# A change to a kernel

A Trainium2 kernel in raw Bass. Each change is traced through the code before it is run; then its result is given, and at the end why.

## The inputs

From the reference program:

~~~python
D_MODEL = 1024
BATCH = 1
SEQ = 512
DEPTH = 2
CHUNK = 64
Q_BLOCK = 128
D_MIX = D_MODEL
N_GROUPS = 4
GROUP_WIDTH = D_MIX // N_GROUPS
HEAD_DIM = 64
GROUP_HEADS = GROUP_WIDTH // HEAD_DIM
MLA_Q_LORA = D_MODEL // 4
MLA_KV_LORA = D_MODEL // 8
MLA_NOPE = HEAD_DIM
MLA_ROPE = HEAD_DIM // 2
MLA_V = HEAD_DIM
ROPE_BASE = 10000.0
DIFF_QK = HEAD_DIM // 2
IDX_HEADS = 8
IDX_DIM = 32
TOPK_MAX = 256
CONV_WIDTH = 3
NUM_BUCKETS = 32
MAX_DISTANCE = 128
N_BIAS_HEADS = 2 * GROUP_HEADS + GROUP_HEADS
NORM_EPS = 1e-6
NEG = -1e30
IN_COLS = sum(w for _, w in IN_SPLITS)
DEPTH_2 = 1
MIX_WIDTH = D_MODEL
N_HEADS = MIX_WIDTH // HEAD_DIM
N_HEADS_B = N_HEADS // 4
N_HEADS_A = N_HEADS - N_HEADS_B
WIDTH_A = N_HEADS_A * HEAD_DIM
WIDTH_B = N_HEADS_B * HEAD_DIM
DILATED_PATTERNS = ((128, 1), (512, 4), (2048, 16))
DIL_BLOCK = 128
MOBA_BLOCK = 256
MOBA_TOPK = 3
MOBA_QCHUNK = 64
N_MEM = 256
CROSS_HEADS = 4
CROSS_HEAD_DIM = D_MODEL // CROSS_HEADS
REL_BUCKETS = 32
def setup_inputs(seed=0):
    out = dict(first_inputs(seed))
    for name, value in second_inputs(seed + 1).items():
        if name != "x":
            out[name + "_2"] = value
    return out
def setup_inputs(seed=0):
    import zlib
    import numpy as np
    out = dict(_drawn_inputs(seed))
    spreads = {}
    factors = {'mla_qa_g': 8.0,
     'mla_kva_g': 7.48,
     'g_out_b_2': 3.321,
     'g_cross_2': 8.0,
     'g_mem_2': 8.0,
     'g_ffn2_2': 3.751}
    for name, (base, spread) in spreads.items():
        noise = np.random.default_rng([zlib.crc32(name.encode()), seed]).standard_normal(out[name].shape)
        drawn = base * np.exp(spread * noise) if base else spread * noise
        out[name] = __import__('jax').numpy.asarray(drawn.astype(out[name].dtype))
    for name, factor in factors.items():
        out[name] = (out[name] * factor).astype(out[name].dtype)
    return out
~~~

## The kernel

This version passes the check below. Parts that the changes do not touch are left out, as marked.

~~~python
from contextlib import ExitStack
import numpy as np
import concourse.bass as bass
from concourse import mybir
P = 128
S = 512
D = 1024
KC = D // P
NT = S // P
NQB = S // P
DEPTH = 2
CHUNK = 64
# ... lines 13 to 16 left out
HD = 64
# ... lines 18 to 20 left out
RING = 4
SLOT = 8 * P
LAYER_SLOTS = 44
FFN_SLOTS = 2 * FC + 3 * KC
FFN1_AT = DEPTH * LAYER_SLOTS
PAIR_AT = FFN1_AT + FFN_SLOTS
# ... lines 27 to 30 left out
ARENA = 27304
# ... lines 32 to 39 left out
WARM = 8
X_ORDER = (1, 2, 3, 0, 4, 5, 6, 7)
# ... lines 42 to 48 stand in the diff
           "VN1", "VT2", "DB1", "VT3", "SQ0", "VN2", "SK0", "SQ1", "VN3", "SK1", "SS0", "DC0", "SR0", "DC1", "SR1",
           "GT4", "GT5", "DH0", "DH1", "GT6", "GT7")
JOBS = ("QI0", "QI1", "KR", "CQ0", "CQ1", "CKV", "BQ0", "BK0", "VT0") + tuple(n for n in FILLERS if n[:2] not in ("VN", "UK", "UV")) \
    + tuple(f"OUT{c}" for c in range(KC))
JOB = {name: n for n, name in enumerate(JOBS)}
J_OUT, LAYER_JOBS = JOB["OUT0"], len(JOBS)
LATENTS = ("CQ0", "CQ1", "CKV")
# ... lines 56 to 62 stand in the diff
POOL_LOWS = len(LAYER_POOL)
FFN_JOBS = 2 * FC + KC
FFN1_JOB = PRE_JOBS + DEPTH * LAYER_JOBS
MIX_WINDOWS = (
    ("Q1", "K1", "VT1"),
# ... lines 68 to 77 left out
MIX_GUESTS = {"Q1": {2: "VN0", 4: "MT0"}, "K1": {4: "MT1"}, "VT1": {4: "MT2"}, "Q2": {1: "MT3", 3: "VN1"},
              "K2": {0: "MSUM"}, "Q3": {1: "VN2", 4: "MROOT"}, "Q4": {1: "VN3"},
              "Q5": {1: "VN4"}, "Q6": {1: "VN5"}, "Q7": {1: "VN6"}, "KV8": {1: "VN7"}}
MIX_ORDER = ["Q0", "K0", "VT0"] + [part for names in MIX_WINDOWS for name in names
                                   for part in (*dict.fromkeys(MIX_GUESTS.get(name, {}).values()), name)] \
# ... lines 83 to 168 left out
def fill_plan():
    pieces = []
    for name in FILLERS:
        if name in SLOT_OF:
            pieces += [(name, k, 0.68) for k in range(KC)]
        else:
            pieces.append((name, 0, {"UQ": 2.9, "UK": 0.5, "UV": 0.5, "VN": 0.5, "SS": 1.0, "SR": 1.0}[name[:2]]))
    plan, at = [], 0
# ... lines 177 to 193 left out
assert END["UV1"] < 2 and END["VN0"] < 4 < END["VN1"] < B_STEPS and END["VN2"] >= B_STEPS - 1
# ... lines 195 to 197 left out
for _fills in PLAN:
    _at = [n for n, (name, k) in enumerate(_fills) if 2 * (n + 1) <= len(_fills)]
    EARLY.append([_fills[n][0] for n in _at if _fills[n][0] not in [name for name, k in _fills[n + 1:]] and _fills[n][0][:2] != "DH"])
    FIRST.append([_fills[n][0] for n in _at if 7 * (n + 1) <= 3 * len(_fills) and _fills[n][0] not in [name for name, k in _fills[n + 1:]]
                  and _fills[n][0] in PREP and _fills[n][0][:2] != "UV"])
assert END["VN0"] < 3 and END["VN1"] < END["VT3"] and END["UQ2"] + 4 < B_STEPS and END["SK0"] < C_STEP and END["SK1"] < C_STEP + 4
# ... lines 204 to 211 left out
ROPE_STEPS, ROPE_OUT = (5, 6, 7), (8, 9, 10, 11)
assert END["UQ0"] < ROPE_STEPS[0] and ROPE_STEPS[-1] < ROPE_OUT[0] and ROPE_OUT[-1] < B_STEPS
# ... lines 214 to 220 stand in the diff
Y_ORDER = sorted(range(KC), key=lambda c: (Y_HIGH[c], c))
assert Y_ORDER.index(2) < Y_ORDER.index(3) < Y_ORDER.index(6) < Y_ORDER.index(7) and max(Y_HIGH.values()) < LAST_STEP
# ... lines 223 to 226 left out
def mix_plan():
    plan = [[] for _ in range(MIX_FILLED)]
    for w, names in enumerate(MIX_WINDOWS):
        pieces = []
        for name in names:
            guests, seen = MIX_GUESTS.get(name, {}), []
# ... lines 233 to 282 left out
def rounded(ap):
    return ap.bitcast(F32R)
def build(nc, x, wstream, params, gains, tab1, tab2, hot1, hot2, rope, ident_in, mem, lines1, lines2, out):
    ctx = ExitStack()
    with ctx:
# ... lines 288 to 293 left out
        def over(name, of, shape, word=0):
            return nc.alloc_sbuf_tensor_at(name, shape, F32, offset=place[of] + 4 * word)
        def sem(name):
            return ctx.enter_context(nc.semaphore(name))
        def bank(name):
            return ctx.enter_context(nc.psum_tensor(name, [P, S], F32))
        proj = [bank("proj0"), bank("proj1")]
# ... lines 301 to 303 left out
        ring = sb("ring", [P, RING, SLOT])
        wlo = over("wlo", "ring", [P, RING, SLOT])
# ... lines 306 to 314 left out
        ones = over("ones", "filled", [P, P])
# ... lines 316 to 320 left out
        factors = over("factors", "tmp", [P, 2, S]), over("factors2", "tanh", [P, 2, S])
        sqg = [tanh[:, 0, :], tanh[:, 1, :], pT[:, 1, :], tmp[:, 0, :], tmp[:, 1, :]]
        sq_last = pT[:, 0, :]
        arena = sb("arena", [P, ARENA])
# ... lines 325 to 334 left out
        at = [0]
        def view(*shape):
            n = int(np.prod(shape))
            v = arena[:, at[0]:at[0] + n]
# ... lines 339 to 344 left out
        idx_lo = over("idx_lo", "arena", [P, 3, S], at[0])
        qidxT, kidxT, widx = view(2, S), view(S), view(NT, 8)
        vstage = qidxT
        idx_hi = over("idx_hi", "arena", [P, 3, S], at[0])
        yhi = over("yhi", "arena", [P, KC, S], at[0])
        qA_lo, kA_lo = over("qA_lo", "arena", [P, 4, S], at[0]), over("kA_lo", "arena", [P, 4, S], at[0] + 4 * S)
        qA, kA, krope = view(4, S), view(4, S), view(2, S)
        ropes = view(2, S)
        bq_hi, bk_hi = over("bq_hi", "yT", [P, 2, S], 4 * S), over("bk_hi", "yT", [P, 2, S], 6 * S)
        bq_lo, bk_lo, cq_lo, ck_lo = (over(name, "arena", [P, 2, S], at[0] + 2 * S * n)
                                      for n, name in enumerate(("bq_lo", "bk_lo", "cq_lo", "ck_lo")))
# ... lines 356 to 363 stand in the diff
        index = view(NQB - 1, S)
        relu = dBC
        qA_hi = over("qA_hi0", "arena", [P, 2, S], at[0]), over("qA_hi1", "yT", [P, 2, S], 4 * S)
        kA_hi = over("kA_hi0", "arena", [P, 2, S], at[0] + 2 * S), over("kA_hi1", "yT", [P, 2, S], 6 * S)
# ... lines 368 to 375 left out
        at[0] = 0
        xnat = view(NT, D)
        at[0] = at_v
        linebuf, hotbuf, tabbuf = view(FW), view(FW), view(N_B1 + N_B2)
        at[0] = 0
        yhi2 = over("yhi2", "arena", [P, KC, S], at[0])
        bias2 = view(N_B2 + 1, S)
        qlo2, klo2 = over("qlo2", "arena", [P, 2, S], at[0]), over("klo2", "arena", [P, 2, S], at[0] + 2 * S)
# ... lines 384 to 386 left out
        memhi = over("memhi", "arena", [P, KC, MEM], at[0] + 2 * D)
        memlo = over("memlo", "arena", [P, KC, MEM], at[0] + 2 * D + KC * MEM)
# ... lines 389 to 392 left out
        qhi2, khi2 = over("qhi2", "arena", [P, 2, S], at[0]), over("khi2", "arena", [P, 2, S], at[0] + 2 * S)
        cqT2 = view(KC, S)
        cq_hi2, ck_hi2 = over("cq_hi2", "arena", [P, KC, S], at2 + 2 * D), over("ck_hi2", "arena", [P, KC, MEM], (N_B2 + 1) * S)
        cq_lo2, ck_lo2 = over("cq_lo2", "arena", [P, KC, S], at[0] - KC * S), over("ck_lo2", "arena", [P, KC, MEM], at2 + 6 * D)
        at[0] = at2
# ... lines 398 to 400 left out
        inner_hi = over("inner_hi", "arena", [P, FC, S], inner_at)
        inner_lo = over("inner_lo", "arena", [P, FC, S], inner_at + FC * S)
        wload = [sem(f"wload{s}") for s in range(RING)]
# ... lines 404 to 436 left out
        krope_moved, krope_step, kA_ready = sem("krope_moved"), sem("krope_step"), sem("kA_ready")
        latsq_ready, latsq_added = sem("latsq_ready"), sem("latsq_added")
        latsum_done, latent_ready = sem("latsum_done"), sem("latent_ready")
        rope_step, qrope_swapped, qrope_ready, qA_ready = sem("rope_step"), sem("qrope_swapped"), sem("qrope_ready"), sem("qA_ready")
        up_done, up_out, uq_loaded = sem("up_done"), sem("up_out"), sem("uq_loaded")
# ... lines 442 to 449 left out
        UP_BANK = {"UK0": turned[0], "UK1": turned[1], "UV0": opsum[1], "UV1": opsum[0]}
# ... lines 451 to 498 left out
        def bank_of(L, name):
            return layer_job(L, name) % 2
# ... lines 501 to 529 left out
        block = ctx.enter_context(nc.Block())
        @block.sync
        def _(sp):
            def load_x(eng, piece, tok):
                cols = slice(piece * S, (piece + 1) * S)
                eng.dma_start(xnat[:, tok, cols], x[tok * P:(tok + 1) * P, cols]).then_inc(x_loaded[piece][tok], 16)
            def load_w0(half, loaded):
                cols = slice(half * SLOT // 2, (half + 1) * SLOT // 2)
                sp.dma_start(ring[:, 0, cols], wstream[TAKE_FROM[0]][:, cols]).then_inc(loaded, 16)
# ... lines 539 to 545 left out
            sp.dma_start(ring[:, 1, :], wstream[TAKE_FROM[1]]).then_inc(wload[1], 16)
# ... lines 547 to 552 left out
            for s in range(2, RING):
                sp.dma_start(ring[:, s, :], wstream[TAKE_FROM[s]]).then_inc(wload[s], 16)
# ... lines 555 to 566 left out
            def load_queries(n, s):
# ... lines 568 to 570 left out
                for k in range(2):
                    for a in range(2):
                        sp.dma_start(nope[:, a, k, :, :], src[:, 2 * a:2 * a + 2, k, 0:HD]).then_inc(uq_loaded if a or k else wload[s], 16)
                for k in range(2):
                    sp.dma_start(ropes_of[:, k, :, :], src[:, :, k, HD:HD + 32]).then_inc(uq_loaded, 16)
            def load(n, s):
                src = wstream[n] if isinstance(n, int) else wstream[bass.ds(n, 1)].rearrange("a p n -> p (a n)")
                sp.dma_start(ring[:, s, :], src).then_inc(wload[s], 16)
            for L in range(DEPTH):
                for i in range(LAYER_SLOTS):
# ... lines 581 to 585 left out
                    sp.wait_ge(job_done, layer_job(L, JOBS[SLOT_JOB[i]]) + 1)
                    if i == SLOT_OF["UK"]:
                        sp.wait_ge(up_done, L * 4 + 2)
                    if i == SLOT_OF["UV"]:
                        sp.wait_ge(up_done, L * 4 + 4)
# ... lines 591 to 599 left out
            def load_v(n):
                u, block = (stream_of(n) - PAIR_AT - 4 * KC) % 2, stream_of(n) // 2 * 2
                assert (PAIR_AT + 4 * KC) % 2 == 0
                src = bass.AP(wstream.tensor, block * P * SLOT + u * 4 * P, [[SLOT, P], [P * SLOT, 2], [1, 4 * P]])
                sp.dma_start(ring[:, n % RING, :].rearrange("p (b n) -> p b n", b=2), src).then_inc(wload[n % RING], 16)
# ... lines 605 to 635 left out
        def _(pool):
# ... lines 637 to 648 left out
            def low_half(s, h, half):
                cols = slice(half * SLOT // 2, (half + 1) * SLOT // 2)
# ... lines 651 to 668 left out
            for half, loaded in enumerate((w0_loaded, wload[0])):
                pool.wait_ge(loaded, 16)
                for q in (2 * half, 2 * half + 1):
                    cols = slice(q * SLOT // 4, (q + 1) * SLOT // 4)
                    pool.tensor_copy(rounded(whi[:, 0, cols]), ring[:, 0, cols]).then_inc(w0_hi if q < 3 else hi_ready, 1)
                cols = slice(half * SLOT // 2, (half + 1) * SLOT // 2)
# ... lines 675 to 681 left out
            pool.wait_ge(wload[1], 16)
            for half in range(2):
                cols = slice(half * SLOT // 2, (half + 1) * SLOT // 2)
                last_copy = pool.tensor_copy(rounded(whi[:, 1, cols]), ring[:, 1, cols])
# ... lines 686 to 695 left out
            def layer(L):
                def prepare_after(name):
                    for i in PREP.get(name, ()):
# ... lines 699 to 702 left out
                rows = slice(HD, HD + 32)
                prepare_after("QI1")
                prepare_after("KR")
                after_low(SLOT_OF["CQ1"])
# ... lines 707 to 711 left out
                prepare_after("CQ0")
                prepare_after("CQ1")
                pool.wait_ge(latsq_ready, L * 3 + 2)
                pool.tensor_tensor(sq[:, 0, :], sq[:, 0, :], sq[:, 1, :], ALU.add).then_inc(latsq_added, 1)
                prepare_after("CKV")
                prepare_after("BQ0")
# ... lines 718 to 721 left out
                prepare_after("VT0")
                if L == 0:
# ... lines 724 to 732 stand in the diff
                        pool.tensor_tensor(qswap, qswap, ropes[:, 1, :], ALU.mult).then_inc(rope_step, 1)
                    elif part == 1:
# ... lines 735 to 738 left out
                def low_b(name):
# ... lines 740 to 742 left out
                    pool.tensor_tensor(rounded(lo[:, pair, :]), src[:, pair, :], hi[:, pair, :], ALU.subtract).then_inc(b_ready, 1)
                    pool.wait_ge(b_ready, L * 4 + (n + 1))
                def low_c(name):
                    src, hi, lo = C_PARTS[name]
                    n, pair = C_NAMES.index(name), int(name[2])
                    pool.wait_ge(chi_ready, L * 4 + (n + 1))
# ... lines 749 to 755 stand in the diff
                    pool.tensor_tensor(rounded(lo[0:96, h, :]), src[0:96, h, :], hi[h // 2][0:96, h % 2, :], ALU.subtract).then_inc(kA_ready, 1)
                def c_bias(a):
# ... lines 758 to 764 left out
                    pool.tensor_tensor(cbias[:, n % 4, 0:width(qb)], index[:, qb - 1, 0:width(qb)],
                                       rising(bias1[:, 8 + 2 * pair + h, :], width(qb)), ALU.add).then_inc(cbias_ready, 1)
# ... lines 767 to 772 stand in the diff
                            low_c(name)
                        if name == "SS0":
# ... lines 775 to 778 left out
                    for which, h in A_LOW.get(s, ()):
# ... lines 780 to 841 left out
        def _(pe):
# ... lines 843 to 846 left out
            def turn_x(piece, tok):
                pe.wait_ge(x_loaded[piece][tok], 16)
# ... lines 849 to 876 left out
            def norm_spread(r):
                pe.wait_ge(spread_ready, r + 1)
                spread_parts(turned[1], factors[0]).then_inc(spread_done, 1)
            def products(b, s, h, blocks, hi, lo, rhs, first=True, last=True, there=None):
                for n, k in enumerate(blocks):
                    if there is not None:
                        there(k)
                    cols = slice(k % 8 * P, (k % 8 + 1) * P)
# ... lines 885 to 922 left out
            def second_job(b):
                pe.wait_ge(hi_ready, 2)
                for k in range(KC + LOW_LAG1):
# ... lines 926 to 934 left out
                    if k >= LOW_LAG1:
                        n = k - LOW_LAG1
                        mm = pe.matmul(b, rounded(wlo[:, 1, n * P:(n + 1) * P]), rounded(hhi[:, n, :]), start=False,
# ... lines 938 to 945 left out
            for L in range(DEPTH):
                def bank_free(name):
                    pe.wait_ge(job_free[bank_of(L, name)], uses(L, name))
# ... lines 949 to 957 left out
                def in_chunk(name, k, there=None):
                    i = SLOT_OF[name]
# ... lines 960 to 964 left out
                    mm = products(proj[bank_of(L, name)][:, :], i % RING, half_of(i), [k], hhi, hlo, chunk_of,
# ... lines 966 to 971 left out
                def raw_slot(name):
                    i = SLOT_OF[name]
                    pe.wait_ge(wload[i % RING], L * (16 * LAYER_SLOTS // RING) + 16 * (i // RING + 1))
                    return ring[:, i % RING, :]
# ... lines 976 to 982 stand in the diff
                        pe.wait_ge(o_free[n - 2], L * 3 + 1)
                    if n == 2:
# ... lines 985 to 1000 left out
                if L == 0:
                    first_job(proj[bank_of(L, "QI0")][:, :])
                    second_job(proj[bank_of(L, "QI1")][:, :])
                else:
                    in_job("QI0", h_there)
                    in_job("QI1", spread_there)
# ... lines 1007 to 1010 left out
                in_job("KR")
                in_job("CQ0", turn_w)
# ... lines 1013 to 1038 left out
                for k in range(KC):
                    in_chunk("VT0", k)
                    if k == 2:
                        pe.wait_ge(spread_ready, L * LAYER_ROOTS + (R_LATENT + 1))
# ... lines 1043 to 1064 stand in the diff
                    bank_free("SS0")
                    for pair in range(2):
# ... lines 1067 to 1069 left out
                def subln_spread(pair):
                    b = proj[bank_of(L, f"SR{pair}")]
# ... lines 1072 to 1079 left out
                def fill(name, k):
                    kind = name[:2]
                    if name in SLOT_OF:
# ... lines 1083 to 1085 left out
                    elif kind == "UQ":
                        up_q(int(name[2]))
                    elif kind == "UK":
                        up_k(int(name[2]))
                    elif kind == "UV":
# ... lines 1091 to 1095 left out
                def scores(s):
# ... lines 1097 to 1102 left out
                        pe.wait_ge(min_ready, L * LAYER_SM + 2 * s)
                    if s == B_STEPS // 2:
# ... lines 1105 to 1120 stand in the diff
                            for u in range(4):
                                branch, pair, qb, h, m = UNITS[2 * s + u]
# ... lines 1123 to 1128 left out
                    def parts(t, b, q_part, k_part, first, last):
                        branch, pair, qb, h, m = UNITS[2 * t + b]
                        q, W = slice(qb * P, (qb + 1) * P), width(qb)
                        rows = slice(HD * h + 32 * m, HD * h + 32 * m + 32) if branch == "B" else slice(HD * h, HD * h + HD)
# ... lines 1133 to 1137 left out
                    if branch == "A":
                        for b in range(2):
                            hh, q, W = 2 * pair + b, slice(qb * P, (qb + 1) * P), width(qb)
# ... lines 1141 to 1145 left out
                    else:
                        (q_hi, q_lo), (k_hi, k_lo) = ((bq_hi, bq_lo), (bk_hi, bk_lo)) if branch == "B" else ((cq_hi, cq_lo), (ck_hi, ck_lo))
# ... lines 1148 to 1233 left out
            def spread_there(r):
                def there(k):
                    if r != R_FIRST and k == SPREAD_CHUNK:
                        norm_spread(r)
                    if r == R_FIRST and k == SPREAD_CHUNK + 1:
                        pe.wait_ge(first_ready, 1)
                        spread_parts(turned[1], factors[0]).then_inc(spread_done, 1)
                    if r == R_FIRST and k == SPREAD_CHUNK + 2:
                        pe.wait_ge(spread_ready, R_FIRST + 1)
                        spread_parts(turned[0], factors[1]).then_inc(R1_ready, 1)
# ... lines 1244 to 1284 left out
            def kv_chunk(name, k):
# ... lines 1286 to 1293 left out
                if n < KC:
                    cols = slice(k * P, (k + 1) * P)
# ... lines 1296 to 1298 left out
                else:
                    u, t = n % 2, k // 4
                    kk, tok = 4 * u + k % 4, slice(t * P, (t + 1) * P)
# ... lines 1302 to 1450 left out
            spread_parts(turned[0], factors[0]).then_inc(heads_spread, 1)
            late_lows(MIX_JOB["OUT1"], MIXOUT_AT + 1, 3)
            pe.wait_ge(spread_ready, R_HEADS + 1)
            spread_parts(turned[1], factors[1]).then_inc(spread_done, 1)
# ... lines 1455 to 1532 left out
        def _(act):
            def load_x(piece, tok):
                cols = slice(piece * S, (piece + 1) * S)
                act.dma_start(xnat[:, tok, cols], x[tok * P:(tok + 1) * P, cols]).then_inc(x_loaded[piece][tok], 16)
# ... lines 1537 to 1543 left out
            def square_x(tok, half):
                act.wait_ge(x_loaded[half][tok], 16)
                act.activation((prob, pT)[half][:, tok, :], xnat[:, tok, half * S:(half + 1) * S], ACT.Square,
                               accum_out=ms[:, NT * half + tok:NT * half + tok + 1]).then_inc(xsq_ready, 1)
# ... lines 1548 to 1553 left out
            def high(src, dst, ready, scale=1.0):
                act.activation(rounded(dst), src, ACT.Copy, scale=scale).then_inc(ready, 1)
# ... lines 1556 to 1562 left out
            def make_high2(n, half=None):
                if half != 1:
                    act.wait_ge(wload[n % RING], 16 * (n // RING + 1))
# ... lines 1566 to 1598 left out
            for L in range(DEPTH):
# ... lines 1600 to 1602 left out
                def prepare_after(name):
                    for i in PREP.get(name, ()):
                        act.wait_ge(wload[i % RING], L * (16 * LAYER_SLOTS // RING) + 16 * (i // RING + 1))
                        act.wait_ge(job_done, layer_job(L, JOBS[SLOT_JOB[half_before(i)]]) + 1)
                        if i == SLOT_OF["KR"]:
                            at = SLOT_OF["KI"]
                            act.wait_ge(wload[at], L * (16 * LAYER_SLOTS // RING) + 16)
# ... lines 1610 to 1614 left out
                if L > 0:
                    act.wait_ge(wload[1], L * (16 * LAYER_SLOTS // RING) + 16)
                    act.wait_ge(job_done, layer_job(L, "QI0"))
# ... lines 1618 to 1625 left out
                for n, name in enumerate(("QI0", "QI1")):
# ... lines 1627 to 1629 left out
                    high(qidxT[:, n, :], idx_hi[:, n, :], idx_hi_ready)
# ... lines 1631 to 1635 left out
                prepare_after("KR")
# ... lines 1637 to 1640 left out
                high(kidxT, idx_hi[:, 2, :], idx_hi_ready)
                wait_out(act, L, "KR")
# ... lines 1643 to 1645 left out
                prepare_after("CQ0")
                def square_latent(n):
                    wait_out(act, L, LATENTS[n])
                    act.activation(sq[:, n, :], cqn[:, n, :] if n < 2 else ckvn, ACT.Square).then_inc(latsq_ready, 1)
                def high_b(name):
                    wait_out(act, L, name)
                    high(B_PARTS[name][0][:, int(name[2]), :], B_PARTS[name][1][:, int(name[2]), :], bhi_ready)
                def high_c(name):
                    wait_out(act, L, name)
                    high(C_PARTS[name][0][:, int(name[2]), :], C_PARTS[name][1][:, int(name[2]), :], chi_ready)
# ... lines 1656 to 1668 left out
                act.activation(lam[:, 2:4], lam[:, 0:2], ACT.Exp).then_inc(lam_exp, 1)
                def copy_v(n):
# ... lines 1671 to 1676 stand in the diff
                    src = take(name)
                    if n == 0:
                        act.activation(qrope, src[:, :], ACT.Copy, scale=-(96 ** -0.5)).then_inc(job_free[bank_of(L, name)], 1)
                    else:
                        act.activation(qA[0:HD, 2 * n - 2, :], src[0:HD, :], ACT.Copy, scale=-(96 ** -0.5))
                        act.activation(qA[0:HD, 2 * n - 1, :], src[HD:P, :], ACT.Copy, scale=-(96 ** -0.5))\
                            .then_inc(job_free[bank_of(L, name)], 1)
                def copy_rope(h):
                    act.wait_ge(qrope_ready, L + 1)
                    act.activation(qA[HD:HD + 32, h, :], qrope[32 * h:32 * h + 32, :], ACT.Copy).then_inc(qA_ready, 1)
# ... lines 1687 to 1694 stand in the diff
                        act.wait_ge(qA_ready, L * LAYER_QA + 4)
                        src, dst = qA[0:96, heads, :], qA_hi[pair][0:96, :, :]
                    high(src, dst, up_out if (which, pair) == ("K", 0) else qA_ready)
                def copy_up_k(pair):
                    act.wait_ge(up_done, L * 4 + (pair + 1))
                    act.activation(kA[0:HD, 2 * pair, :], UP_BANK[f"UK{pair}"][0:HD, :], ACT.Copy)
                    act.activation(kA[0:HD, 2 * pair + 1, :], UP_BANK[f"UK{pair}"][HD:P, :], ACT.Copy).then_inc(up_out, 1)
                def copy_up_v(half):
                    act.wait_ge(up_done, L * 4 + (half + 3))
                    act.activation(vA[:, 2 * half:2 * half + 2, :], UP_BANK[f"UV{half}"][:, :].rearrange("p (t c) -> p t c", c=256), ACT.Copy)\
                        .then_inc(up_out, 1)
# ... lines 1706 to 1720 left out
                def high_y(c):
# ... lines 1722 to 1727 left out
                    high(yT[:, c, :], yhi[:, c, :], y_hi)
                def after_jobs(s):
                    for name in sorted(ENDED[s], key=lambda name: name[:2] != "VN"):
                        if name[:2] == "UQ":
# ... lines 1732 to 1734 left out
                        if name[:2] != "UV" and name not in FIRST[s]:
# ... lines 1736 to 1740 left out
                for s in range(LAST_STEP):
# ... lines 1742 to 1750 left out
                    for name in ENDED[s] if s < FILL_STEPS else ():
                        if name[:2] == "UK":
                            copy_up_k(int(name[2]))
                        elif name[:2] == "UV":
                            copy_up_v(int(name[2]))
                            if name in PREP:
                                prepare_after(name)
                    if s < STEPS:
# ... lines 1759 to 1764 stand in the diff
                    if 1 <= s <= FILL_STEPS:
                        for name in ENDED[s - 1]:
# ... lines 1767 to 1797 left out
            act.wait_ge(wload[1], 16 * (FFN1_AT // RING + 1))
            act.wait_ge(job_done, FFN1_JOB)
            make_high(1, 1)
            def ffn(j0, n0, f, norm):
# ... lines 1802 to 1815 left out
                def prepare_up(i, s):
                    act.wait_ge(wload[(s + 2) % RING], i * 16 + 16 * ((n0 + s + 2) // RING + 1))
# ... lines 1818 to 1984 left out
        def _(dve):
            def make_low(s, h, count):
                dve.wait_ge(hi_ready, count)
                dve.tensor_tensor(rounded(wlo[:, s, :]), ring[:, s, :], whi[:, h, :], ALU.subtract).then_inc(lo_ready, 1)
# ... lines 1989 to 1994 left out
            def low_y(count, c, high=yhi2):
                dve.wait_ge(y_hi, count)
                dve.tensor_tensor(rounded(ylo[:, c, :]), yT[:, c, :], high[:, c, :], ALU.subtract).then_inc(y_ready, 1)
# ... lines 1998 to 2010 left out
            def split_factors(r, n):
# ... lines 2012 to 2014 left out
                dve.tensor_tensor(ms[:, 0:n], ms[:, 0:n], ms[:, 2 * NT:2 * NT + n], ALU.subtract).then_inc(split_step, 1)
# ... lines 2016 to 2052 left out
            for n, c in enumerate(X_ORDER):
                dve.wait_ge(hh_ready, n + 1)
                dve.scalar_tensor_tensor(rounded(hlo[:, c, :]), xT[:, 0, :] if c == 0 else x_bank[c][:, :],
                                         par[:, P_NORM + c:P_NORM + c + 1], hhi[:, c, :],
                                         ALU.mult, ALU.subtract).then_inc(h_ready, 1)
# ... lines 2058 to 2068 left out
            for L in range(DEPTH):
# ... lines 2070 to 2076 left out
                def out_of(name, dst, scale=1.0):
                    scaled(dst, take(name)[:, :], R[:, :], scale).then_inc(job_free[bank_of(L, name)], 1)
# ... lines 2079 to 2088 left out
                def low_idx(n):
                    src = qidxT[:, n, :] if n < 2 else kidxT
                    dve.wait_ge(idx_hi_ready, L * 3 + (n + 1))
                    dve.tensor_tensor(rounded(idx_lo[:, n, :]), src, idx_hi[:, n, :], ALU.subtract).then_inc(idx_lo_ready, 1)
# ... lines 2093 to 2102 left out
                scaled(krope[HD + 32:P, 1, :], src[HD + 32:P, :], R[HD + 32:P, :]).then_inc(job_free[bank_of(L, "KR")], 1)
# ... lines 2104 to 2143 left out
                dve.tensor_tensor(lam[:, 4:5], lam[:, 3:4], lam[:, 2:3], ALU.subtract).then_inc(lam_ready, 1)
                dve.tensor_tensor(lam[:, 6:7], par[:, P_SUBLN:P_SUBLN + 1], par[:, P_LCOMP:P_LCOMP + 1], ALU.mult).then_inc(lam_ready, 1)
                dve.wait_ge(lam_ready, L * 3 + 2)
                dve.tensor_tensor(lam[:, 5:6], lam[:, 4:5], par[:, P_LINIT:P_LINIT + 1], ALU.subtract).then_inc(lam_ready, 1)
# ... lines 2148 to 2151 left out
                for n, name in enumerate(B_NAMES[:2]):
                    src, hi, lo = B_PARTS[name]
                    dve.wait_ge(bhi_ready, L * 4 + (n + 1))
                    dve.tensor_tensor(rounded(lo[:, 0, :]), src[:, 0, :], hi[:, 0, :], ALU.subtract).then_inc(b_ready, 1)
                dve.wait_ge(spread_done, L * 2 + 2)
                for c in range(3):
                    t = cqn[:, c, :] if c < 2 else ckvn
                    dve.scalar_tensor_tensor(t, t, par[:, P_QA + c:P_QA + c + 1], turned[1 - c // 2][:, :], ALU.mult, ALU.mult)\
                        .then_inc(latent_ready, 1)
# ... lines 2161 to 2166 stand in the diff
                        dve.tensor_scalar(index[:, qb - 1, 0:width(qb)], index[:, qb - 1, 0:width(qb)], TAKEN / 2, NEG,
                                          ALU.is_gt, ALU.mult).then_inc(mask_ready, 1)
# ... lines 2169 to 2199 left out
                def o_out(o):
                    branch, pair = "BAC"[o // 2], o % 2
# ... lines 2202 to 2208 stand in the diff
                        dve.wait_ge(gate_ready, L * 8 + (c + 1))
                        dve.tensor_tensor(yT[:, c, :], opsum[pair][:, :], yT[:, c, :], ALU.mult).then_inc(o_free[pair], 1)
# ... lines 2211 to 2234 left out
                def subln_mean():
# ... lines 2236 to 2238 left out
                    dve.scalar_tensor_tensor(ms[:, :], src[:, 0:4 * NT], 1.0 / HD, beps, ALU.mult, ALU.add)\
                        .then_inc(job_free[bank_of(L, "SS0")], 1)
                def subln_out(pair):
                    name = f"SR{pair}"
                    dve.scalar_tensor_tensor(oB[:, pair, :], oB[:, pair, :], lam[:, 6:7], take(name)[:, :],
                                             ALU.mult, ALU.mult).then_inc(job_free[bank_of(L, name)], 1)
# ... lines 2245 to 2315 left out
            def ffn(j0, n0, f, next_norm):
                s0 = split_no(n0)
                def up_jobs(i, first=False):
                    for s in range(2):
# ... lines 2320 to 2326 left out
                        scaled(tmp[:, s, :], proj[j % 2][:, :], R[:, :]).then_inc(job_free[j % 2], 1)
# ... lines 2328 to 2347 left out
                def low_inner(c, s):
# ... lines 2349 to 2351 left out
                    dve.tensor_tensor(rounded(at(inner_lo)), tmp[:, s, :], at(inner_hi), ALU.subtract).then_inc(inner_ready, 1)
# ... lines 2353 to 2410 left out
            def low_qk(name):
                which, n = "QK".index(name[0]), int(name[1:])
                dve.wait_ge(qkhi_ready, 2 * n + which + 1)
                dve.tensor_tensor(rounded((qlo2, klo2)[which][:, n % 2, :]), (qT2, kT2)[which][:, n % 2, :],
                                  (qhi2, khi2)[which][:, n % 2, :], ALU.subtract).then_inc(qk_ready, 1)
# ... lines 2416 to 2418 left out
            def low_heads(p):
                c = PAIR_ORDER[p]
                dve.wait_ge(y_hi, KC * DEPTH + p - GROUP_B + 1)
                dve.scalar_tensor_tensor(rounded(ylo[:, c, :]), yT[:, c, :], gain_of(G_OUT)(c), yhi2[:, c, :],
                                         ALU.mult, ALU.subtract).then_inc(y_ready, 1)
# ... lines 2424 to 2501 left out
            def residual_heads(c):
                j = MIX_JOB[f"OUT{c}"]
                dve.wait_ge(job_done, j + 1)
                dve.tensor_tensor(tmp[:, c % 2, :], proj[j % 2][:, :], R[:, :], ALU.mult).then_inc(out_step, 1)
# ... lines 2506 to 2518 left out
            for half in range(2):
                dve.wait_ge(ckhi_ready, half + 1)
                dve.tensor_tensor(rounded(ck_lo2[:, 4 * half:4 * half + 4, :]), ckT2[:, 4 * half:4 * half + 4, :],
                                  ck_hi2[:, 4 * half:4 * half + 4, :], ALU.subtract).then_inc(ck_ready, 1)
            dve.wait_ge(R_ready, DEPTH + 4)
            def after_cq(c):
                j = MIX_JOB[f"CQ{c}"]
                dve.wait_ge(job_done, j + 1)
                scaled(cqT2[:, c, :], proj[j % 2][:, :], R[:, :], -1.0 / 16).then_inc(job_free[j % 2], 1)
# ... lines 2528 to 2530 left out
                dve.tensor_tensor(rounded(cq_lo2[:, c, :]), cqT2[:, c, :], cq_hi2[:, c, :], ALU.subtract).then_inc(cq_ready, 1)
# ... lines 2532 to 2578 left out
    both = _blocks(gu).reshape(2, FC, P, SLOT).transpose(1, 0, 2, 3).reshape(2 * FC, P, SLOT)
    d = _pad(_blocks(down), 3 * SLOT).reshape(KC, P, 3, SLOT).transpose(0, 2, 1, 3).reshape(3 * KC, P, SLOT)
    return [both, d]
def _layer_slots(w_in, w_uq, w_ukv, w_out):
# ... lines 2583 to 2585 left out
    p, at = {}, 0
# ... lines 2587 to 2591 left out
    cols = [p["c_qidx"]] + [p["c_kidx"]] * 4 + [_pad(p["c_widx"], HD), kr, swap]
# ... lines 2593 to 2672 left out
~~~

## The check

Each version is built for the chip and then run in the instruction-level simulator with its race detector on. The run must end, and the outputs must be finite and agree with the reference within bounds. A version can fail by a data race, a semaphore race, a deadlock, NaN or inf, wrong values, a read of memory that it has not written, or a refusal by the build. The simulator fills memory that was never written with NaN and refuses most reads of bytes that still belong to an earlier tile.

## Change 1, to the kernel above

~~~diff
--- before.py
+++ after.py
@@ -42,7 +42,7 @@
 STREAM = ("QI0", "QI1", "KI", "KR", "CQ0", "CQ1", "CKV", "BQ0", "BQ1", "BK0", "BK1", "SQ0", "SQ1", "SK0", "SK1",
           "VT0", "VT1", "VT2", "VT3", "GT0", "GT1", "GT2", "GT3", "UQ", "UK", "UV", "GT4", "GT5", "GT6", "GT7",
           "DB0", "DB1", "DC0", "DC1", "DH0", "DH1") + tuple(f"OUT{c}" for c in range(KC))
-TAKE = ("QI0", "QI1", "KR", "KI", "CQ0", "CQ1", "CKV", "BQ0", "BK0", "VT0", "BQ1", "BK1", "UK", "UV", "VT1", "UQ",
+TAKE = ("QI0", "QI1", "KR", "KI", "CQ0", "CQ1", "CKV", "BQ0", "BK0", "VT0", "BQ1", "UK", "UV", "BK1", "VT1", "UQ",
         "GT0", "GT1", "GT2", "GT3", "DB0", "VT2", "DB1", "VT3", "SQ0", "SK0", "SQ1", "SK1", "DC0", "DC1",
         "GT4", "GT5", "DH0", "DH1", "GT6", "GT7") + tuple(f"OUT{c}" for c in range(KC))
 FILLERS = ("BQ1", "UK0", "UK1", "UV0", "UV1", "BK1", "VN0", "VT1", "UQ0", "UQ1", "GT0", "UQ2", "GT1", "GT2", "GT3", "DB0",
@@ -56,7 +56,7 @@
 IDX_JOBS = ("CQ1", "CKV", "BQ0", "BK0")
 TAKE_FROM = [STREAM.index(name) for name in TAKE]
 SLOT_OF = {name: i for i, name in enumerate(TAKE)}
-SLOT_JOB = [JOB[{"UQ": "UQ2", "UK": "BK1", "UV": "BK1", "KI": "KR"}.get(name, name)] for name in TAKE]
+SLOT_JOB = [JOB[{"UQ": "UQ2", "UK": "BQ1", "UV": "BQ1", "KI": "KR"}.get(name, name)] for name in TAKE]
 RAW = tuple(SLOT_OF[name] for name in ("KI", "UK", "UV", "UQ"))
 LAYER_SPLIT = LAYER_SLOTS - len(RAW)
 LAYER_POOL = [i for i in range(4, SLOT_OF["OUT0"]) if i not in RAW]
@@ -214,7 +214,7 @@
 A_HIGH = {ROPE_STEPS[-1] + 2: ("K", 0), ROPE_OUT[-1] + 1: ("Q", 0), B_STEPS - 1: ("K", 1), B_STEPS: ("Q", 1)}
 A_LOW = {ROPE_STEPS[-1] + 3: (("K", 0),), ROPE_STEPS[-1] + 4: (("K", 1),), ROPE_OUT[-1] + 2: (("Q", 0),), ROPE_OUT[-1] + 3: (("Q", 1),),
          B_STEPS: (("K", 2), ("K", 3)), B_STEPS + 1: (("Q", 2),), B_STEPS + 2: (("Q", 3),)}
-LAYER_KA, LAYER_QA, LAYER_UP = 12, 7, 5
+LAYER_KA, LAYER_QA, LAYER_UP, LAYER_LATENT = 16, 7, 10, 6
 LAST_STEP = FILL_STEPS + 4
 Y_HIGH = {0: C_STEP, 1: O_STEP[3] + 1, 2: END["SR0"] + 1, 3: END["SR1"] + 1, 4: O_STEP[4] + 1, 5: O_STEP[5],
           6: max(END["GT6"], END["DH0"]) + 3, 7: max(END["GT7"], END["DH1"]) + 3}
@@ -356,8 +356,12 @@
         cq_hi, ck_hi = over("cq_hi", "arena", [P, 2, S], at[0]), over("ck_hi", "arena", [P, 2, S], at[0] + 2 * S)
         bqT, bkT, cqT, ckT = view(2, S), view(2, S), view(2, S), view(2, S)
         cqn, ckvn = cqT, ckT[:, 0, :]
+        cqn_lo, ckvn_lo = cq_lo, ck_lo[:, 0, :]
+        uk_hi, uv_hi, uq_hi = factors[1][:, 0, 0:2 * P], factors[1][:, 0, 2 * P:4 * P], factors[0][:, :, :].rearrange("p a b -> p (a b)")[:, 0:6 * P]
         at_v = at[0]
         vA, vBC = view(NT, 4 * HD), view(NT, 8 * HD)
+        latent_hi = over("latent_hi", "arena", [P, 3, S], at[0])
+        cqn_hi, ckvn_hi = latent_hi[:, 0:2, :], latent_hi[:, 2, :]
         dBC = view(4, S)
         dB, dC = dBC[:, 0:2, :], dBC[:, 2:4, :]
         dU = tmp
@@ -724,9 +728,18 @@
                     mask_bias1()
                 after_low(SLOT_OF["BK1"])
                 pool.wait_ge(relu_ready, L * IDX_UNITS + IDX_UNITS)
+                pool.wait_ge(up_out, L * LAYER_UP + 4)
+                for k in range(2):
+                    pool.tensor_tensor(rounded(cqn_lo[:, k, :]), cqn[:, k, :], cqn_hi[:, k, :], ALU.subtract).then_inc(kA_ready, 1)
+                pool.wait_ge(kA_ready, L * LAYER_KA + 2)
                 for h in range(4):
                     pool.tensor_tensor(kA[rows, h, :], krope[rows, 0, :], krope[rows, 1, :], ALU.add).then_inc(kA_ready, 1)
-                pool.wait_ge(kA_ready, L * LAYER_KA + 4)
+                pool.wait_ge(kA_ready, L * LAYER_KA + 6)
+                def low_queries():
+                    slot = SLOT_OF["UQ"] % RING
+                    pool.wait_ge(up_out, L * LAYER_UP + 9)
+                    for cols in (slice(4 * P, 6 * P), slice(0, 4 * P)):
+                        pool.tensor_tensor(rounded(wlo[:, slot, cols]), ring[:, slot, cols], uq_hi[:, cols], ALU.subtract).then_inc(kA_ready, 1)
                 def q_rope(part):
                     if part == 0:
                         pool.wait_ge(qrope_swapped, 128 * (L + 1))
@@ -749,7 +762,7 @@
                     pool.tensor_tensor(rounded(lo[:, pair, :]), src[:, pair, :], hi[:, pair, :], ALU.subtract).then_inc(c_ready, 1)
                 def low_a(which, h):
                     if which == "K" and h < 2:
-                        pool.wait_ge(up_out, L * LAYER_UP + 5)
+                        pool.wait_ge(up_out, L * LAYER_UP + 10)
                     else:
                         pool.wait_ge(qA_ready, L * LAYER_QA + (5 + h // 2 + (which == "Q" and h >= 2)))
                     src, hi, lo = (qA, qA_hi, qA_lo) if which == "Q" else (kA, kA_hi, kA_lo)
@@ -767,6 +780,8 @@
                 for s in range(FILL_STEPS):
                     for name in ENDED[s]:
                         prepare_after(name)
+                        if name == "UV1":
+                            low_queries()
                         if name in B_NAMES:
                             low_b(name)
                         if name in C_NAMES:
@@ -976,7 +991,7 @@
                 def turn_v(n):
                     wait_out(pe, L, f"VT{n}")
                     if n == 0:
-                        pe.wait_ge(up_out, L * LAYER_UP + 4)
+                        pe.wait_ge(up_out, L * LAYER_UP + 8)
                     if n == 1:
                         pe.wait_ge(turn_out, L * LAYER_GR + (END["VN1"] - 1))
                     if n >= 2:
@@ -1043,22 +1058,29 @@
                         spread_parts(turned[1], factors[0])
                         spread_parts(turned[0], factors[1]).then_inc(spread_done, 1)
                 def up_q(n):
-                    w, b = raw_slot("UQ"), proj[bank_of(L, f"UQ{n}")]
-                    pe.wait_ge(uq_loaded, 80 * (L + 1))
+                    slot, b = SLOT_OF["UQ"] % RING, proj[bank_of(L, f"UQ{n}")]
+                    pe.wait_ge(kA_ready, L * LAYER_KA + (7 if n == 0 else 8))
                     bank_free(f"UQ{n}")
                     for k in range(2):
                         block = 2 * ((n + 2) % 3) + k
-                        mm = pe.matmul(b[:, :], w[:, block * P:(block + 1) * P], cqn[:, k, :], start=(k == 0), stop=(k == 1))
+                        cols = slice(block * P, (block + 1) * P)
+                        for p, (w, v) in enumerate(((uq_hi[:, cols], cqn_hi), (uq_hi[:, cols], cqn_lo), (wlo[:, slot, cols], cqn_hi))):
+                            mm = pe.matmul(b[:, :], rounded(w), rounded(v[:, k, :]), start=(k == 0 and p == 0), stop=(k == 1 and p == 2))
                     mm.then_inc(job_done, 1)
                 def up_k(pair):
-                    w, b = raw_slot("UK"), UP_BANK[f"UK{pair}"]
-                    pe.wait_ge(latent_ready, L * 3 + 3)
-                    pe.matmul(b[:, :], w[:, pair * P:(pair + 1) * P], ckvn, start=True, stop=True).then_inc(up_done, 1)
+                    slot, b = SLOT_OF["UK"] % RING, UP_BANK[f"UK{pair}"]
+                    cols = slice(pair * P, (pair + 1) * P)
+                    pe.wait_ge(latent_ready, L * LAYER_LATENT + 5)
+                    for p, (w, v) in enumerate(((uk_hi[:, cols], ckvn_hi), (uk_hi[:, cols], ckvn_lo), (wlo[:, slot, cols], ckvn_hi))):
+                        mm = pe.matmul(b[:, :], rounded(w), rounded(v), start=(p == 0), stop=(p == 2))
+                    mm.then_inc(up_done, 1)
                 def up_v(half):
-                    w, b = raw_slot("UV"), UP_BANK[f"UV{half}"]
+                    slot, b = SLOT_OF["UV"] % RING, UP_BANK[f"UV{half}"]
+                    pe.wait_ge(latent_ready, L * LAYER_LATENT + 6)
                     for t in range(2):
-                        tok = (2 * half + t) * P
-                        mm = pe.matmul(b[:, t * 256:(t + 1) * 256], ckvn[:, tok:tok + P], w[:, 0:2 * P], start=True, stop=True)
+                        tok = slice((2 * half + t) * P, (2 * half + t + 1) * P)
+                        for p, (v, w) in enumerate(((ckvn_hi, uv_hi), (ckvn_hi, wlo[:, slot, 0:2 * P]), (ckvn_lo, uv_hi))):
+                            mm = pe.matmul(b[:, t * 256:(t + 1) * 256], rounded(v[:, tok]), rounded(w), start=(p == 0), stop=(p == 2))
                     mm.then_inc(up_done, 1)
                 def subln_sum():
                     b = proj[bank_of(L, "SS0")]
@@ -1105,16 +1127,16 @@
                         pe.wait_ge(b_ready, L * 4 + 4)
                     if s == B_STEPS:
                         wait_out(pe, L, "UQ1", "UQ2")
-                        pe.wait_ge(kA_ready, L * LAYER_KA + 8)
+                        pe.wait_ge(kA_ready, L * LAYER_KA + 12)
                     if s == B_STEPS + 4:
-                        pe.wait_ge(kA_ready, L * LAYER_KA + 12)
+                        pe.wait_ge(kA_ready, L * LAYER_KA + 16)
                     if s == C_STEP:
                         pe.wait_ge(c_ready, L * 4 + 2)
                     if s == C_STEP + 4:
                         pe.wait_ge(c_ready, L * 4 + 4)
                     if quad_step(s):
                         if s == 2:
-                            pe.wait_ge(up_out, L * LAYER_UP + 3)
+                            pe.wait_ge(up_out, L * LAYER_UP + 7)
                         if quad_out(s) == 0 and quad_out(s - 2) == 1:
                             pe.wait_ge(o_free[0], L * 3 + 1)
                         for p, (q_part, k_part) in enumerate(((bq_hi, bk_hi), (bq_hi, bk_lo), (bq_lo, bk_hi))):
@@ -1671,6 +1693,19 @@
                     act.wait_ge(v_turned, L * 4 + (n + 1))
                     act.activation(vBC[:, :, n * P:(n + 1) * P], V_BANK[n][:, :].rearrange("p (t c) -> p t c", c=P), ACT.Copy)\
                         .then_inc(v_copied, 1)
+                def raw_loaded(name):
+                    i = SLOT_OF[name]
+                    act.wait_ge(wload[i % RING], L * (16 * LAYER_SLOTS // RING) + 16 * (i // RING + 1))
+                    return ring[:, i % RING, :]
+                def high_queries():
+                    w = raw_loaded("UQ")
+                    act.wait_ge(uq_loaded, 80 * (L + 1))
+                    high(w[:, 0:6 * P], uq_hi, up_out)
+                act.wait_ge(latent_ready, L * LAYER_LATENT + 3)
+                high(ckvn, ckvn_hi, up_out)
+                high(raw_loaded("UK")[:, 0:2 * P], uk_hi, up_out)
+                high(raw_loaded("UV")[:, 0:2 * P], uv_hi, up_out)
+                high(cqn, cqn_hi, up_out)
                 prepare_after("VT0")
                 def copy_up_q(n):
                     name = f"UQ{n}"
@@ -1687,8 +1722,8 @@
                 def high_a(which, pair):
                     heads = slice(2 * pair, 2 * pair + 2)
                     if which == "K":
-                        act.wait_ge(up_out, L * LAYER_UP + (pair + 1))
-                        act.wait_ge(kA_ready, L * LAYER_KA + 4)
+                        act.wait_ge(up_out, L * LAYER_UP + (pair + 5))
+                        act.wait_ge(kA_ready, L * LAYER_KA + 6)
                         src, dst = kA[0:96, heads, :], kA_hi[pair][0:96, :, :]
                     else:
                         wait_out(act, L, f"UQ{pair + 1}")
@@ -1759,6 +1794,8 @@
                         for a in (2 * s, 2 * s + 1):
                             softmax_exp(L * LAYER_SM + (a + 1), a % 4, width(step_qb(s)),
                                         first_sum(s) if s < B_STEPS and a == 2 * s else None)
+                    if s == 1:
+                        high_queries()
                     queries_end = any(name[:2] == "UQ" for name in ENDED[s]) if s < FILL_STEPS else False
                     if queries_end:
                         after_jobs(s)
@@ -2161,6 +2198,12 @@
                 for n in range(TOPK_FIRST, TOPK_EARLY):
                     topk_half(n)
                 stage_v(0)
+                dve.wait_ge(up_out, L * LAYER_UP + 1)
+                dve.tensor_tensor(rounded(ckvn_lo), ckvn, ckvn_hi, ALU.subtract).then_inc(latent_ready, 1)
+                for n, (name, w_hi) in enumerate((("UK", uk_hi), ("UV", uv_hi))):
+                    slot = SLOT_OF[name] % RING
+                    dve.wait_ge(up_out, L * LAYER_UP + (n + 2))
+                    dve.tensor_tensor(rounded(wlo[:, slot, 0:2 * P]), ring[:, slot, 0:2 * P], w_hi, ALU.subtract).then_inc(latent_ready, 1)
                 def mask():
                     for qb in range(1, NQB):
                         dve.wait_ge(topk_step, L * steps + (steps - 3 + qb))
@@ -2202,7 +2245,7 @@
                     dve.wait_ge(pv_done, L * LAYER_GR + 8 * (o + 1))
                     if branch == "B":
                         if pair == 0:
-                            dve.wait_ge(kA_ready, L * LAYER_KA + 4)
+                            dve.wait_ge(kA_ready, L * LAYER_KA + 6)
                         dve.tensor_copy(oB[:, pair, :], opsum[pair][:, :]).then_inc(o_free[pair], 1)
                     else:
                         c = pair + 4 * (branch == "C")
~~~

### Trace

1. The hunks, in order.
   - `TAKE`: BK1 moves behind UK and UV. Indices become BQ1 10, UK 11, UV 12, BK1 13, VT1 14, UQ 15. `SLOT_JOB` of UK and UV becomes BQ1.
   - Constants: `LAYER_KA` 16, `LAYER_UP` 10, `LAYER_LATENT` 6.
   - Views: `cqn_lo`, `ckvn_lo`; `uk_hi`, `uv_hi` in `factors[1]` (tanh); `uq_hi` in `factors[0]` (tmp); `latent_hi` over arena where `dBC` begins.
   - Pool: low of cqn, new `kA_ready` counts, `low_queries`, `low_a` waits 10.
   - PE: `turn_v`, `up_q`, `up_k`, `up_v`, waits in `scores`.
   - ACT: five new `high` calls, `high_a` counts, `high_queries` at s == 1.
   - DVE: low of ckvn and of the UK and UV weights; `o_out` waits 6.

2. Ring slots. With RING = 4, UK is in slot 3, UV 0, BK1 1, VT1 2, UQ 3. The occupants before them are BQ0 (7), BK0 (8), VT0 (9), BQ1 (10), UK (11). Does the sync queue stall on itself? At i = 11 it waits for job BQ1 and `up_done, L * 4 + 2`; at i = 12 for `L * 4 + 4`; at i = 13 for BK1. `FILLERS` runs BQ1, UK0, UK1, UV0, UV1, BK1, the same order. BK1's load needs only VT0. Had `SLOT_JOB` of UK stayed at BK1, loads behind it would wait longer; the new value matches. 44 slots divide by 4, so layer 1 uses the same slots. The code of `PREP` and `after_low` is left out; the order of the split slots among themselves does not change, because UK and UV are in `RAW`.

3. `up_out` counts, all incremented by ACT in its order. ckvn 1, UK 2, UV 3, cqn 4; copy_up_k 5 and 6; copy_up_v 7 and 8; high_queries 9; `high_a("K", 0)` 10. Could 9 come before 8? `END["UV1"] < 2` holds by assert, and within step 1 the loop over `ENDED[s]` stands before `high_queries()`. `high_a` K 0 is at step 9 of `A_HIGH`. So `turn_v` 8, `scores` 7 (UV0, in `opsum[1]`), `low_a` 10 and `high_a` `pair + 5` each name the right increment, and 10 per layer equals `LAYER_UP`.

4. `kA_ready` counts, all by Pool: two cqn lows (2), four krope adds (6), two `low_queries` (8), eight `low_a` (16). Pool waits for 2, then for 6. PE's 12 and 16 are the old 8 and 12 plus 4. `up_q(0)` uses `block = 2 * ((0 + 2) % 3) + k` = 4, 5, and the first slice is `slice(4 * P, 6 * P)`, so 7 suffices. For n = 1 the blocks are 0, 1 and for n = 2 they are 2, 3, in the second slice, count 8. `o_out` and `high_a` waiting 6 covers the four adds.

5. `latent_ready`, all by DVE: 3 from the scaling loop, then ckvn low 4, UK low 5, UV low 6. `up_k` waits 5, `up_v` 6, and ACT waits 3. The total is 6 per layer.

6. Is `cqn_lo` a clobber? `cq_lo` starts at `at[0] + 2 * S * 2`, and `cqT` is the third view from the same `at[0]`, so `cqn_lo` is `cqn` in place, and `ckvn_lo` is `ckvn` in place. The pass is elementwise on identical addresses. ACT must have read the raw values first: ckvn high gives `up_out` 1, which DVE awaits; cqn high gives 4, which Pool awaits. PE reads after `kA_ready` 7, which comes after 2 on Pool. No one reads the raw latent afterwards in the printed lines.

7. Likewise `wlo = over("wlo", "ring", ...)` is in place over the ring. DVE's UK low waits for `up_out` 2, raised after ACT waited for `wload` and read the slot; UV likewise with 3. Pool's UQ low waits for 9, behind `raw_loaded("UQ")` and `uq_loaded, 80 * (L + 1)`. Six descriptors sets: one raises `wload`, three plus two raise `uq_loaded` by 16 each, 80 in all. Freeing of the slots waits for `up_done` or job UQ2, so no load overtakes a PE read.

8. `uk_hi` and `uv_hi` in tanh. The previous reader is the spread of the latent roots, `spread_parts(turned[0], factors[1]).then_inc(spread_done, 1)`. DVE waits `spread_done, L * 2 + 2` before scaling, and ACT waits for that scaling. Two times 256 words fit in `factors[1][:, 0, :]` of 512. The same spread closes tmp for `uq_hi`, 768 of 1024 words. The next writes to tanh belong to gates whose code is left out; GT0 comes after UV1 and BK1 in `FILLERS`. `dU = tmp` has its users left out; the `DH` jobs come after UQ2.

9. `latent_hi` is `dBC[:, 0:3, :]`, and `relu = dBC`. Are relu readers finished when ACT writes `ckvn_hi`? The accumulation lines are left out. ACT's write follows the DVE scaling, and that stands behind the lows of BQ0 and BK0, the last of `IDX_JOBS`; nothing printed shows a later reader. Next writers are the DB0, DB1 and DC0 outputs, behind UQ2 in `FILLERS`, and so behind the last PE read of `cqn_hi`.

10. Deadlock candidates. ACT now waits for `latent_ready` 3 before `prepare_after("VT0")`. DVE gets there from VT0 on PE, whose own halves were prepared earlier by name order; no printed wait of that stretch needs BK1. UV's load needs BK0 only. PE's `up_k` waits for DVE, which waits for `stage_v(0)` (VT0) and ACT's 1 to 3: no cycle. At s == 1 ACT waits for UQ's load, which needs `up_done` 2, and UK1 has ended by then since `copy_up_k` stood earlier. Pool stalls at UV1 until ACT has run `high_queries` in step 1; that needs scores of step 1 and DVE's minima, for which b lows of BQ0 and BK0, made on DVE, suffice. No return wait on Pool is printed.

11. PE operands. Each product has both sides `rounded` and every operand was written through `rounded`: the highs by ACT's `high`, the lows by Pool or DVE. Three products are hi·hi, hi·lo, lo·hi. In `up_v` the `start` of t = 1 clears bits of the bank (the Trainium skill's page on PSUM says bits, not data), and the group of t = 0 is closed by then, so its sums remain. The bank fits: 2 × 256 fp32. `turned[0]` is overwritten only after `latent_ready` 5, past the DVE reads.

12. Weighing. Counts agree everywhere, in-place lows are ordered, and no cycle shows. The riskiest new access is ACT's write of `ckvn_hi` and `cqn_hi` into the bytes of `relu`; `act.wait_ge(latent_ready, L * LAYER_LATENT + 3)` orders it behind DVE, with the relu readers left out. Next is tmp for `uq_hi`, whose hidden users could collide. The forecast is that the version will pass.

Verdict before the run: it passes the check (chance of passing: 77 in 100).

### Result

The version passed the check. It also gave the right result on a Trainium2 chip.

## Why change 1 passed

A near version failed with a data race:

~~~text
RaceCondition: Serialization hazard (Pool instruction with Q7 core 4 reading SBUF partitions 64-79 then Pool instruction with Q7 core 0 reading SBUF partitions 64-79): the earlier instruction is Pool instruction #47 and engine Pool is only synchronized with Pool instructions through #44 when the current instruction issues; two Q7 cores both reading, or both writing, the same 16 SBUF partitions at the same time can corrupt data and hang the Pool engine (seen on trn2 hardware). Make the Pool engine wait for the earlier instruction's completion before it issues the current one.
Earlier instruction:
[cut]
~~~

From that version to this one:

~~~diff
--- before.py
+++ after.py
@@ -732,4 +732,5 @@
                 for k in range(2):
                     pool.tensor_tensor(rounded(cqn_lo[:, k, :]), cqn[:, k, :], cqn_hi[:, k, :], ALU.subtract).then_inc(kA_ready, 1)
+                pool.wait_ge(kA_ready, L * LAYER_KA + 2)
                 for h in range(4):
                     pool.tensor_tensor(kA[rows, h, :], krope[rows, 0, :], krope[rows, 1, :], ALU.add).then_inc(kA_ready, 1)
~~~

The fragile place is on Pool, between the two new `cqn_lo` subtractions and the `krope` adds. The subtractions cover all partitions from 0, so core 4 serves 64-79. The adds use `rows = slice(HD, HD + 32)`, 64 to 95, and cores are counted from the operand's start, so core 0 serves 64-79. The two touch different bytes, yet two cores read the same 16 partitions. The rule, stated by the message, is that Pool must wait for the earlier instruction's completion. The Trainium skill's GPSIMD page supports only part: consecutive Pool instructions are no barrier between cores.

`pool.wait_ge(kA_ready, L * LAYER_KA + 2)` supplies that wait, since both subtractions increment `kA_ready`. The near version lacks exactly this line; its message names core 4 then core 0 on 64-79, synchronized only through #44. The pair is likely the second subtraction, #47, and an add. Going back to operands that start at 0 is guarded by `pool.wait_ge(kA_ready, L * LAYER_KA + 6)`.

Elsewhere the in-place lows hold because each waits for the high's `up_out` count.

The trace in hindsight. The forecast was right, but the main risk was not seen. Step 4 notes "Pool waits for 2, then for 6" only as a count; it never asks why 2 is needed between instructions that share no data, and step 12 ranks the relu bytes as riskiest. Recounted: `up_out` 4 + 4 + 1 + 1 = 10, `kA_ready` 2 + 4 + 2 + 8 = 16, `latent_ready` 3 + 3 = 6, `uq_loaded` 5 × 16 = 80. Steps 2, 8, 9 and 10 rest partly on left-out lines; the pass settles their doubts about relu, tmp, tanh and cycles for the simulator. The chip run shows a right result, not that every such order is safe.

To carry over. When whole-tile Pool instructions are put in front of Pool instructions whose operands start at another partition, map each Q7 core from the operand's start and look for a completion wait between them, even if they share no bytes.
